# A change to a kernel

A Trainium2 kernel in raw Bass. Each change is traced through the code before it is run; then its result is given, and at the end why.

## The inputs

From the reference program:

~~~python
D_MODEL = 1024
BATCH = 1
SEQ = 512
DEPTH = 2
N_MIXERS = 2
RWKV_HEAD_SIZE = 64
RWKV_HEADS = D_MODEL // RWKV_HEAD_SIZE
DECAY_LORA = 64
AAA_LORA = 64
GATE_LORA = 160
GN_EPS = 64e-5
N_SHIFT_BRANCHES = 6
POOL_WINDOWS = (2, 4, 8, 16)
POOL_GROUPS = 4
POOL_GROUP_WIDTH = D_MODEL // POOL_GROUPS
PEER_HEADS = 8
N_KEYS = 128
N_EXPERTS = N_KEYS * N_KEYS
PEER_TOPK = 16
PEER_DK = 256
PEER_DK_HALF = PEER_DK // 2
PEER_BLOCK = 128
ALPHA = (2 * DEPTH) ** 0.25
BETA = (8 * DEPTH) ** -0.25
LN_EPS = 1e-5
N_MOD = 6
kernel_name = 'hybrid_rwkv7_pool_peer_deepnorm_adaln'
_drawn_inputs = setup_inputs
def setup_inputs(seed: int = 0) -> dict:
    key = jax.random.key(seed)
    ks = list(jax.random.split(key, 32))
    D = D_MODEL
    n_rwkv = (DEPTH + 1) // 2
    n_pool = DEPTH // 2
    H, N = RWKV_HEADS, RWKV_HEAD_SIZE
    return {
        'x': _normal(ks[0], (BATCH, SEQ, D), 1.0),
        'c': _normal(ks[1], (BATCH, D), 1.0),
        'ada_w': _normal(ks[2], (DEPTH, D, N_MOD * D), D ** -0.5),
        'ada_b': _normal(ks[3], (DEPTH, N_MOD * D), 0.02),
        'ln_g': 1.0 + _normal(ks[4], (DEPTH, 2, D), 0.05),
        'ln_b': _normal(ks[5], (DEPTH, 2, D), 0.02),
        'rw_mu': jax.random.uniform(ks[6], (n_rwkv, N_SHIFT_BRANCHES, D), jnp.float32),
        'rw_w_rkv': _normal(ks[7], (n_rwkv, 3, D, D), D ** -0.5),
        'rw_w0': jax.random.uniform(ks[8], (n_rwkv, D), jnp.float32, -6.0, -1.0),
        'rw_w1': _normal(ks[9], (n_rwkv, D, DECAY_LORA), 0.5 * D ** -0.5),
        'rw_w2': _normal(ks[10], (n_rwkv, DECAY_LORA, D), 0.5 * DECAY_LORA ** -0.5),
        'rw_a0': _normal(ks[11], (n_rwkv, D), 0.1),
        'rw_a1': _normal(ks[12], (n_rwkv, D, AAA_LORA), D ** -0.5),
        'rw_a2': _normal(ks[13], (n_rwkv, AAA_LORA, D), AAA_LORA ** -0.5),
        'rw_g1': _normal(ks[14], (n_rwkv, D, GATE_LORA), D ** -0.5),
        'rw_g2': _normal(ks[15], (n_rwkv, GATE_LORA, D), GATE_LORA ** -0.5),
        'rw_k_k': 0.85 + _normal(ks[16], (n_rwkv, D), 0.05),
        'rw_k_a': 1.0 + _normal(ks[17], (n_rwkv, D), 0.05),
        'rw_r_k': _normal(ks[18], (n_rwkv, H, N), 0.1),
        'rw_lnx_g': 1.0 + _normal(ks[19], (n_rwkv, D), 0.05),
        'rw_lnx_b': _normal(ks[20], (n_rwkv, D), 0.02),
        'rw_w_o': _normal(ks[21], (n_rwkv, D, D), BETA * D ** -0.5),
        'pl_w_in': _normal(ks[22], (n_pool, D, D), D ** -0.5),
        'pl_w_grp': _normal(ks[23], (n_pool, POOL_GROUPS, POOL_GROUP_WIDTH, POOL_GROUP_WIDTH), POOL_GROUP_WIDTH ** -0.5),
        'pl_scale': 1.0 + _normal(ks[24], (n_pool, D), 0.1),
        'pl_w_out': _normal(ks[25], (n_pool, D, D), BETA * D ** -0.5),
        'pe_w_q': _normal(ks[26], (DEPTH, D, PEER_HEADS * PEER_DK), D ** -0.5),
        'pe_keys': _normal(ks[27], (DEPTH, PEER_HEADS, 2, N_KEYS, PEER_DK_HALF), PEER_DK_HALF ** -0.5),
        'pe_u': _normal(ks[28], (DEPTH, N_EXPERTS, D), D ** -0.5),
        'pe_v': _normal(ks[29], (DEPTH, N_EXPERTS, D), BETA),
    }
def setup_inputs(seed=0):
    import zlib
    import numpy as np
    out = dict(_drawn_inputs(seed))
    spreads = {}
    factors = {'rw_w1': 2.95, 'rw_w2': 3.056, 'rw_a0': 3.197, 'rw_lnx_g': 3.126, 'rw_lnx_b': 4.54}
    for name, (base, spread) in spreads.items():
        noise = np.random.default_rng([zlib.crc32(name.encode()), seed]).standard_normal(out[name].shape)
        drawn = base * np.exp(spread * noise) if base else spread * noise
        out[name] = __import__('jax').numpy.asarray(drawn.astype(out[name].dtype))
    for name, factor in factors.items():
        out[name] = (out[name] * factor).astype(out[name].dtype)
    return out
~~~

## The kernel

This version passes the check below. Parts that the changes do not touch are left out, as marked.

~~~python
from contextlib import ExitStack
import concourse.bass as bass
from concourse import mybir
F32 = mybir.dt.float32
F32R = mybir.dt.float32r
U32 = mybir.dt.uint32
ALU = mybir.AluOpType
ACT = mybir.ActivationFunctionType
AX = mybir.AxisListType
P = 128
HEAD = 64
TOPK = 16
# ... lines 13 to 18 left out
LOG_DECAY = -float(2.718281828459045 ** -0.5)
# ... lines 20 to 51 left out
class Arena:
    def __init__(self, nc, prefix, offset, end):
        self.nc, self.prefix, self.offset, self.end = nc, prefix, offset, end
    def __call__(self, name, shape, dtype=F32):
        size = 4
        for n in shape[1:]:
            size *= n
        t = self.nc.alloc_sbuf_tensor_at(f"{self.prefix}_{name}", shape, dtype, offset=self.offset)
        self.offset += (size + 31) // 32 * 32
        assert self.offset <= self.end, f"{self.prefix}_{name} ends at {self.offset} of {self.end}"
        return t
def rows(ap):
    return ap.rearrange("(t p) d -> p t d", p=P)
FIRST_MODS = 2
BESIDE_PRODUCTS = DEPTH * N_MOD - FIRST_MODS
AT_COND, AT_BIAS = 88, 96
COLS = AT_BIAS + DEPTH * N_MOD * 8
SCAN_LEVELS = 5
# ... lines 70 to 76 stand in the diff
    return views
def turn_x(pe, const, x_sb, banks, x_loaded, x_turned, h_made):
    TT, KT = x_sb.shape[1], x_sb.shape[2] // P
    for k in range(KT):
        if k >= 2:
            pe.wait_ge(h_made, k - 1)
        for t in range(TT):
            if k == 0 and x_loaded is not None:
                pe.wait_ge(x_loaded[t], 16)
            mm = pe.transpose(banks[k % 2][:, t * P:(t + 1) * P], x_sb[:, t, k * P:(k + 1) * P], const["ident"][:])
        mm.then_inc(x_turned, 1)
def modulate(nc, dve, const, layer, which, banks, hT, at, x_turned, h_made):
    KT, S = hT.shape[1], 512
    for k in range(KT):
        dve.wait_ge(x_turned, k + 1)
        col = (layer * N_MOD + which) * KT + k
        shift, scale = const["modT"][:, col:col + 1], const["modT"][:, col + KT:col + KT + 1]
        nc.vector.tensor_scalar(hT[:, k, at:at + S], banks[k % 2][:, 0:S], scale, shift, ALU.mult,
                                ALU.add).then_inc(h_made, 1)
def phase_rwkv_products(nc, made, const, arena, rw, xT, p, cols_in, const_in, heads_in, scan_in, ada, mod_rows):
    with ExitStack() as ctx:
        sem = signals(nc, ctx, "rwp_", made, False)
        KT, S = xT.shape[1], xT.shape[2]
        D = KT * P
        TT = S // P
# ... lines 102 to 104 left out
        NH = D // HEAD
# ... lines 106 to 112 left out
        w = [w_own[:, n] for n in range(OWN)] + [rw["s"][:, n] for n in range(MORE)]
# ... lines 114 to 116 left out
        held = rw["held"]
        w1 = held[:, 0:KT * DL].rearrange("p (k e) -> p k e", e=DL)
        a1 = held[:, KT * DL:KT * (DL + AL)].rearrange("p (k e) -> p k e", e=AL)
        g1 = held[:, KT * (DL + AL):KT * (DL + AL + GL)].rearrange("p (k e) -> p k e", e=GL)
        NF = 4
        first_w = [rw[n][:].rearrange("p k s -> p (k s)")[:, 2 * D * b:2 * D * b + 2 * D].rearrange("p (m k q) -> p m k q", m=2, q=P)
# ... lines 123 to 125 left out
        mod_w = [rw[n][:, t] for n in ("g", "v") for t in range(NG)]
        NM = len(mod_w)
        mod_sum = [mod_acc[:], rw["aT"][:].rearrange("p k s -> p (k s)")[:, 0:D]]
# ... lines 129 to 172 left out
        def _(sp):
# ... lines 174 to 207 left out
            sp.dma_start(held[:, 0:scan_in.shape[1]], scan_in).then_inc(held_loaded, 16)
# ... lines 209 to 223 left out
        def _(dve):
# ... lines 225 to 289 left out
            for i, n in enumerate(xs_order):
# ... lines 291 to 298 left out
                if n == 3:
                    n16 = rw["n16"]
                    dve.wait_ge(norm_step, KT)
                    v.tensor_scalar(n16[:], norm_bank[0:NH, :], 1e-24, None, ALU.max).then_inc(norm_max, 1)
# ... lines 303 to 306 left out
            ch(v.reciprocal(n16[:], n16[:]))
# ... lines 308 to 445 left out
        def _(act):
            def take(n, out, func, width=P, bias=0.0):
                act.wait_ge(product_done, n + 1)
                nc.scalar.activation(out, ring[n % RING][0:width, :], func, bias=bias).then_inc(evacuated, 1)
            def take_v(j):
                half, t = divmod(j, TT)
                n = V0 + j if j < RING else V6 + j - RING
                take(n, rw["v"][:, t, half * HALF:(half + 1) * HALF], ACT.Copy)
            def take_gates(half):
                for t in range(TT):
                    take((GA, GB)[half] + t, rw["g"][:, t, half * HALF:(half + 1) * HALF], ACT.Copy)
            act.wait_ge(cols_loaded, 16)
            nc.scalar.activation(sig[:], cols[:, AT_COND:AT_BIAS], ACT.Sigmoid).then_inc(sig_made, 1)
            for m in range(KT):
                take(R0 + m, rw["rT"][:, m], ACT.Copy)
            for m in range(KT):
# ... lines 462 to 464 left out
                nc.scalar.activation(sq[:, m % 2], ring[(K0 + m) % RING], ACT.Square,
                                     scale=cols[:, 64 + m:65 + m]).then_inc(sq_made, 1)
                take(K0 + m, rw["kT"][:, m], ACT.Copy)
# ... lines 468 to 474 left out
            nc.scalar.activation(rw["n16"][:], rw["n16"][:], ACT.Sqrt).then_inc(norm_root, 1)
            for half in range(2):
                for t in range(TT):
                    take(S0 + half * TT + t, rw["s"][:, t, half * HALF:(half + 1) * HALF], ACT.Sigmoid)
# ... lines 479 to 485 left out
            for m in range(KT):
                take(A0 + m, rw["aT"][:, m], ACT.Sigmoid, bias=cols[:, 56 + m:57 + m])
def spread(cols, n):
    return cols.unsqueeze(2).to_broadcast([P, cols.shape[1], n])
def phase_rwkv_scan(nc, made, const, arena, rw, p, D, S, w_o, w_out):
    with ExitStack() as ctx:
        sem = signals(nc, ctx, "scan_", made, True)
        KT, TT = D // P, S // P
        NH = D // HEAD
        RH = NH // 2
        RT = RH * HEAD // P
        STREAMS, SH = 2, RH // 2
        RD = RH * HEAD
        H = HALF_P
        ROUNDS = 2 * TT
        CENTRE = -LOG_DECAY * P / 2
        LV = SCAN_LEVELS
        cols, ident = const["cols"], const["ident"]
        c_kk, c_ka, c_rk = cols[:, 64:72], cols[:, 72:80], cols[:, 80:88]
        held = scan_views(rw["held"])
        masks, pairs = held["masks"], held["pairs"]
        levels = held["levels"].rearrange("p (n q) -> p n q", q=H)
        n16, to_heads = rw["n16"], held["spread"][0:NH].rearrange("h (m q) -> h m q", q=P)
        half_of = [slice(0, H), slice(H, P)]
        other = [slice(H, P), slice(0, H)]
        AR = arena("AR", [P, KT, 2, P])
        BT, KS = arena("BT", [P, KT, P]), arena("KS", [P, KT, P])
        t0, t1 = arena("t0", [P, RT, P]), arena("t1", [P, RT, P])
        rkp = arena("rkp", [P, RT, P])
        state = arena("state", [P, KT, P])
        m4 = arena("m4", [P, 2, RH, 4 * P])
        tt = arena("tt", [P, 2, RH, H])
        zs = arena("zs", [P, RH, H])
        pm = arena("pm", [P, RH, H])
        inv = arena("inv", [P, RH, P])
        nat, factor = arena("nat", [P, 2, RT, P]), arena("factor", [P, RT, P])
        qs, us = arena("qs", [P, RD]), arena("us", [P, RD])
        yc, ysq = arena("yc", [P, RD]), arena("ysq", [P, RD])
        tb = ysq
        lnx_g, lnx_b = arena("lnx_g", [P, D]), arena("lnx_b", [P, D])
        omka, fac, rk_sum = arena("omka", [P, KT]), arena("fac", [P, 2, KT]), arena("rk_sum", [P, KT, 2])
        bonus, up, down = arena("bonus", [P, 3, RH]), arena("up", [P, 1]), arena("down", [P, 1])
        st1, st2 = arena("st1", [P, RH]), arena("st2", [P, RH])
        identR, eyeR = arena("identR", [P, P], F32R), arena("eyeR", [P, SH, H], F32R)
        XY = [ctx.enter_context(nc.psum_tensor(f"scan_xy{s}", [P, 2, 512], F32)) for s in range(STREAMS)]
# ... lines 531 to 537 stand in the diff
        rows_loaded, ready, rk_sum_made, eye_made = sem("rows_loaded"), sem("ready"), sem("rk_sum"), sem("eye")
        kk_made, factor_made, cum_done, nb_done = sem("kk"), sem("factor"), sem("cum"), sem("nb")
        exps_made, stage_made, rk_made, keys_made = sem("exps"), sem("stage"), sem("rk"), sem("keys")
        bonus_done, bonus_taken = sem("bonus"), sem("bonus_taken")
        gram_done, m4_made, pm_made = sem("gram"), sem("m4"), sem("pm")
        d_done, d_taken, last_taken = sem("d"), sem("d_taken"), sem("last_taken")
        z_done, zs_made = sem("z"), sem("zs")
        z6_done, z6_taken, x_done, x_taken = sem("z6"), sem("z6_taken"), sem("x"), sem("x_taken")
        nat_done, nat_taken = sem("nat"), sem("nat_taken")
        q_done, q_taken, u_done, u_taken = sem("q"), sem("q_taken"), sem("u"), sem("u_taken")
        y_done, ds_done, state_made = sem("y"), sem("ds"), sem("state")
        yc_made, sq_made, var_made, dev_made = sem("yc"), sem("sq"), sem("var"), sem("dev")
        rstd_made, y_finished = sem("rstd"), sem("y_finished")
        wo_loaded = [sem(f"wo{k}_loaded") for k in range(KT)]
        wo_rounded, wo_split = sem("wo_hi"), sem("wo_lo")
        block = ctx.enter_context(nc.Block())
        def where(K):
            return K % 2, K // 2, slice(RT * (K % 2), RT * (K % 2) + RT)
        def heads(t):
            return t.rearrange("p (h n) -> p h n", n=HEAD)
        def chunk(name, K):
            r, c, mine = where(K)
            return rw[name][:, mine, c * P:(c + 1) * P]
        def finish_y(eng, ch, K):
            r, c, mine = where(K)
            rd = slice(RD * r, RD * r + RD)
            ch(eng.tensor_tensor(heads(tb[:]), heads(rw["v"][:, c, rd]), spread(bonus[:, K % 3], HEAD), ALU.mult))
            ch(eng.tensor_tensor(heads(yc[:]), heads(yc[:]), spread(st2[:], HEAD), ALU.mult))
            ch(eng.tensor_tensor(tb[:], tb[:], lnx_b[:, rd], ALU.add))
            ch(eng.tensor_tensor(yc[:], yc[:], lnx_g[:, rd], ALU.mult))
            ch(eng.tensor_tensor(yc[:], yc[:], tb[:], ALU.add))
            eng.tensor_tensor(rw["g"][:, c, rd], rw["g"][:, c, rd], yc[:], ALU.mult).then_inc(y_finished, 1)
        @block.sync
        def _(sp):
            sp.dma_start(lnx_g[:], p["lnx_g"].partition_broadcast(P)).then_inc(rows_loaded, 16)
            sp.dma_start(lnx_b[:], p["lnx_b"].partition_broadcast(P)).then_inc(rows_loaded, 16)
            sp.wait_ge(rk_made, ROUNDS)
            sp.wait_ge(stage_made, ROUNDS)
            sp.wait_ge(cum_done, 2 * ROUNDS)
            for k in range(KT):
                sp.dma_start(w_o["raw"][:, k], w_out[k * P:(k + 1) * P, :]).then_inc(wo_loaded[k], 16)
        @block.gpsimd
        def _(pool):
            g = nc.gpsimd
            ch = Chain(pool, sem("pool"))
            def prepare_keys(K):
                r, c, mine = where(K)
                if K > 0:
                    pool.wait_ge(bonus_done, K)
                for m in range(RT):
                    n = RT * r + m
                    ins = g.tensor_scalar(t0[:, m], rw["kT"][:, n, c * P:(c + 1) * P], c_kk[:, n:n + 1], None, ALU.mult)
                ins.then_inc(kk_made, 1)
                if K > 0:
                    pool.wait_ge(stage_made, K)
                for m in range(RT):
                    n = RT * r + m
                    ins = g.tensor_scalar(factor[:, m], rw["aT"][:, n, c * P:(c + 1) * P], c_ka[:, n:n + 1], omka[:, n:n + 1],
                                          ALU.mult, ALU.add)
# ... lines 597 to 607 left out
            for K in range(ROUNDS):
                if K < ROUNDS - 1:
# ... lines 610 to 614 left out
                    finish_y(g, ch, K - 1)
                    pool.wait_ge(y_finished, K)
            for k in range(SPLIT_EARLY):
                pool.wait_ge(wo_rounded, k + 1)
                g.tensor_tensor(w_o["lo"][:, k], w_o["raw"][:, k], w_o["hi"][:, k].bitcast(F32), ALU.subtract).then_inc(wo_split, 1)
        @block.vector
        def _(dve):
            v = nc.vector
            ch = Chain(dve, sem("dve"))
            ch(v.tensor_scalar(omka[:], c_ka, -1.0, 1.0, ALU.mult, ALU.add))
            v.memset(up[:], CENTRE)
            v.memset(down[:], -CENTRE).then_inc(ready, 1)
            ch(v.memset(rk_sum[:], 0.0))
            ch(v.tensor_copy(rk_sum[0:H, :, 0], c_rk[0:H]))
            v.tensor_copy(rk_sum[H:P, :, 1], c_rk[H:P]).then_inc(rk_sum_made, 1)
            v.tensor_copy(identR[:], ident[:])
            v.tensor_copy(eyeR[:], held["eye"].unsqueeze(1).to_broadcast([P, SH, H])).then_inc(eye_made, 1)
# ... lines 632 to 638 stand in the diff
                ch(v.tensor_tensor(t1[:], t0[:], chunk("aT", K), ALU.mult))
            def make_stage(K):
                r, c, mine = where(K)
                dve.wait_ge(exps_made, 2 * K + 2)
                v.scalar_tensor_tensor(out=AR[:, mine, 0], in0=t0[:], scalar=-1.0, in1=AR[:, mine, 0], op0=ALU.mult, op1=ALU.mult)
                ch.send(v.tensor_tensor(BT[:, mine], t1[:], KS[:, mine], ALU.mult))
                v.tensor_tensor(AR[:, mine, 1], AR[:, mine, 1], chunk("rT", K), ALU.mult)
                dve.wait_ge(factor_made, 2 * K + 2)
                ch.wait()
                v.tensor_tensor(KS[:, mine], factor[:], KS[:, mine], ALU.mult).then_inc(stage_made, 1)
            def take_bonus(K):
                dve.wait_ge(bonus_done, K + 1)
                v.tensor_copy(bonus[:, K % 3], bonB[:, 0:RH]).then_inc(bonus_taken, 1)
            def take_gram(K, j):
                dve.wait_ge(gram_done, RH * K + (j // 2 * 2 + 2))
                v.tensor_tensor(m4[:, K % 2, j], G[j], masks, ALU.mult).then_inc(m4_made, 1)
            def take_pairs(K, s):
                mine = slice(SH * s, SH * s + SH)
                dve.wait_ge(m4_made, RH * K + SH * (s + 1))
                for h in range(2):
                    part = half_of[h]
                    ins = v.tensor_tensor(pm[part, mine], m4[part, K % 2, mine, part],
                                          pairs[part].unsqueeze(1).to_broadcast([H, SH, H]), ALU.mult)
                ins.then_inc(pm_made, 1)
            def take_level(K, n, s):
                dve.wait_ge(z_done, STREAMS * LV * K + STREAMS * n + (s + 1))
                v.tensor_tensor(zs[:, SH * s:SH * s + SH], zb[s], levels[:, n].unsqueeze(1).to_broadcast([P, SH, H]),
# ... lines 666 to 680 left out
            def add_state(K):
                r, c, mine = where(K)
                dve.wait_ge(ds_done, K + 1)
                ds = dsB[:, 0:RT * H].rearrange("p (m q) -> p m q", q=H)
                for h in range(2):
                    part = half_of[h]
                    ch.send(v.tensor_tensor(state[part, mine, part], state[part, mine, part], ds[part], ALU.add))
                ch.wait()
                v.tensor_tensor(state[:, mine], state[:, mine], spread(fac[:, K // 2 % 2, mine], P), ALU.mult).then_inc(state_made, 1)
            def round(K, coming, past):
                for s in range(STREAMS):
                    for j in range(SH * s, SH * s + SH):
                        take_gram(K, j)
                    take_pairs(K, s)
                    if s == 0:
                        take_bonus(K)
                if past:
                    centre_y(K - 1)
                for n in range(LV):
                    for s in range(STREAMS):
                        take_level(K, n, s)
                    if n == 0 and past:
                        take_variance(K - 1)
                    if n == 1 and past:
                        invert_deviation(K - 1)
                    if n == 1 and coming:
                        scale_keys(K + 1)
                        scale_products(K + 1)
                    if n == 4:
                        if coming:
                            make_stage(K + 1)
                        if past and K - 1 < ROUNDS - 2:
                            add_state(K - 1)
            scale_keys(0)
            scale_products(0)
            make_stage(0)
            dve.wait_ge(ready, 2)
            for K in range(ROUNDS):
                round(K, K < ROUNDS - 1, K > 0)
            K = ROUNDS - 1
            centre_y(K)
            take_variance(K)
            invert_deviation(K)
            dve.wait_ge(rstd_made, K + 1)
            finish_y(v, ch, K)
        @block.scalar
        def _(act):
            a = nc.scalar
            def decays(K, b):
                r, c, mine = where(K)
                ms, of = slice(RT // 2 * b, RT // 2 * b + RT // 2), slice(mine.start + RT // 2 * b, mine.start + RT // 2 * b + RT // 2)
                act.wait_ge(cum_done, 2 * K + (b + 1))
                if K >= 2:
                    act.wait_ge(y_done, K - 1)
# ... lines 735 to 744 stand in the diff
                if n < LV:
                    a.activation(tt[:, :, mine], tB[s], ACT.Copy).then_inc(d_taken, 1)
                    return
                a.activation(tt[0:H, 0, mine], tB[s][0:H, 0], ACT.Copy)
                a.activation(inv[0:H, mine, H:P], tB[s][0:H, 1], ACT.Copy)
                a.activation(inv[H:P, mine, 0:H], tB[s][H:P, 1], ACT.Copy).then_inc(last_taken, 1)
            def round_wo(k):
                act.wait_ge(wo_loaded[k], 16)
                a.activation(w_o["hi"][:, k], w_o["raw"][:, k], ACT.Copy).then_inc(wo_rounded, 1)
            def root_of_variance(K):
                act.wait_ge(var_made, K + 1)
                a.activation(st2[:], st2[:], ACT.Sqrt).then_inc(dev_made, 1)
            def take_u(K):
                act.wait_ge(u_done, K + 1)
                a.activation(us[:], uB, ACT.Copy).then_inc(u_taken, 1)
            def take_nat(K, b):
                act.wait_ge(nat_done, 2 * K + (b + 1))
                a.activation(nat[:, b].rearrange("p m q -> p (m q)"), natB, ACT.Copy).then_inc(nat_taken, 1)
# ... lines 763 to 772 stand in the diff
                    if n == 0 and past:
                        root_of_variance(K - 1)
                    if n == 2 and coming:
# ... lines 776 to 781 stand in the diff
                act.wait_ge(q_done, K + 1)
                a.activation(qs[:], qB, ACT.Copy).then_inc(q_taken, 1)
                for s in range(STREAMS):
                    act.wait_ge(z6_done, STREAMS * K + (s + 1))
                    a.activation(zs[0:H, SH * s:SH * s + SH], zb[s][0:H], ACT.Copy).then_inc(z6_taken, 1)
                for s in range(STREAMS):
                    act.wait_ge(x_done, STREAMS * K + (s + 1))
                    a.activation(inv[H:P, SH * s:SH * s + SH, H:P], zb[s][H:P], ACT.Copy).then_inc(x_taken, 1)
            act.wait_ge(ready, 1)
            decays(0, 0)
            decays(0, 1)
            act.wait_ge(ready, 2)
            for K in range(ROUNDS):
                round(K, K < ROUNDS - 1, K > 0)
            K = ROUNDS - 1
            take_u(K)
            act.wait_ge(yc_made, K + 1)
            a.activation(ysq[:], yc[:], ACT.Square).then_inc(sq_made, 1)
            root_of_variance(K)
        @block.tensor
# ... lines 802 to 820 stand in the diff
                if K >= 2:
                    pe.wait_ge(state_made, min(K - 1, ROUNDS - 2))
                for m in range(RT):
                    for h in range(2):
                        part = half_of[h]
                        mm = pe.matmul(bonB[part, 2 * m:2 * m + 2], rkp[:, m, part], rk_sum[:, RT * r + m], start=True, stop=True,
                                       skip_group_check=True)
                mm.then_inc(bonus_done, 1)
            def gram_pair(K, j):
                r, c, mine = where(K)
                m = RT * r + j // 2
                ar = [AR[part, m].rearrange("p b q -> p (b q)") for part in half_of]
                for i in range(2):
                    pe.matmul(G[j + i][:, 0:2 * P], BT[half_of[i], m], ar[i], start=True, stop=True)
                for i in range(2):
                    pe.matmul(G[j + i][:, 2 * P:4 * P], KS[half_of[i], m], ar[i], start=True, stop=True).then_inc(gram_done, 1)
            def begin(K, s):
                pe.wait_ge(m4_made, RH * K + SH * (s + 1))
                for b in range(2):
                    pe.matmul(XY[s][:, b, 0:SH * H], identR[:], eyeR[:].rearrange("p i q -> p (i q)"), start=True, stop=False,
                              skip_group_check=True)
                pe.wait_ge(pm_made, STREAMS * K + (s + 1))
                for i in range(SH):
                    j = SH * s + i
                    for h in range(2):
                        part = half_of[h]
                        pe.matmul(tB[s][part, 0, i], pm[part, j], ident[part, part], start=False, stop=True, skip_group_check=True)
                    for h in range(2):
                        part = half_of[h]
# ... lines 850 to 856 stand in the diff
                    for i in range(SH):
                        j = SH * s + i
                        for h in range(2):
                            part = half_of[h]
# ... lines 861 to 866 stand in the diff
                        j = SH * s + i
                        for h in range(2):
                            pe.matmul(tB[s][half_of[h], 0, i], tt[other[h], 1, j], zs[other[h], j], start=False, stop=True,
                                      skip_group_check=True)
                        for h in range(2):
                            mm = pe.matmul(tB[s][other[h], 1, i], zs[other[h], j], tt[other[h], 1, j], start=False, stop=True,
                                           skip_group_check=True)
                    mm.then_inc(d_done, 1)
            def join_lower(K):
                for s in range(STREAMS):
                    pe.wait_ge(last_taken, STREAMS * K + (s + 1))
                    for i in range(SH):
                        j = SH * s + i
                        mm = pe.matmul(zb[s][0:H, i], m4[0:H, K % 2, j, H:P], tt[0:H, 0, j], start=True, stop=True,
                                       skip_group_check=True)
                    mm.then_inc(z6_done, 1)
            def join_upper(K):
# ... lines 884 to 889 left out
            def make_q(K):
# ... lines 891 to 894 left out
                for q in range(RT):
                    m = RT * r + q
                    for h in range(2):
                        pe.matmul(qB[other[h], q * P:(q + 1) * P], AR[:, m, 0, half_of[h]], state[:, m], start=True, stop=False,
# ... lines 899 to 913 left out
            def make_nat(K, b):
                r, c, mine = where(K)
                if b == 0:
                    pe.wait_ge(u_taken, K + 1)
                else:
                    pe.wait_ge(nat_taken, 2 * K + 1)
                for q in range(RT):
                    mm = pe.transpose(natB[:, q * P:(q + 1) * P], (BT, KS)[b][:, RT * r + q], ident[:])
                mm.then_inc(nat_done, 1)
            def make_y(K):
                r, c, mine = where(K)
                b = K % 2
                pe.wait_ge(u_taken, K + 1)
                for q in range(RT):
                    m = RT * r + q
                    for h in range(2):
                        pe.matmul(yB[half_of[h], q * P:(q + 1) * P], AR[:, m, 1, half_of[h]], state[:, m], start=True, stop=False,
# ... lines 931 to 941 left out
            def make_ds(K):
                r, c, mine = where(K)
                pe.wait_ge(nat_taken, 2 * K + 2)
                for q in range(RT):
                    for h in range(2):
                        part, j = half_of[h], 2 * q + h
                        lo = (2 * (RT * r + q) + h) * HEAD
                        out = dsB[part, q * H:(q + 1) * H]
                        pe.matmul(out, nat[:, 0, q, part], us[:, j * HEAD:(j + 1) * HEAD], start=True, stop=False, skip_group_check=True)
                        mm = pe.matmul(out, nat[:, 1, q, part], v_at(c, lo, lo + HEAD), start=False, stop=True, skip_group_check=True)
                mm.then_inc(ds_done, 1)
            def round(K, coming, past):
                keeps = past and K - 1 < ROUNDS - 2
                sum_bonus(K)
                if past:
                    make_u(K - 1)
                gram_pair(K, 4)
                pe.wait_ge(m4_made, RH * K + SH)
                gram_pair(K, 6)
                begin(K, 0)
                if keeps:
                    make_nat(K - 1, 0)
                pe.wait_ge(bonus_taken, K + 1)
# ... lines 965 to 989 stand in the diff
                join_lower(K)
                join_upper(K)
            def first_grams(K):
                pe.wait_ge(stage_made, K + 1)
                if K > 0:
                    pe.wait_ge(last_taken, STREAMS * K)
                gram_pair(K, 0)
# ... lines 997 to 1005 stand in the diff
            K = ROUNDS - 1
            make_u(K)
            make_y(K)
def load_norm_rows(sp, kept, layer, which, mod_rows, ln_g, ln_b, loaded):
    D = ln_g.shape[0]
    g0 = (layer * N_MOD + 3 * which + 2) * D
    for name, row in (("gate", mod_rows[g0:g0 + D]), ("g_row", ln_g), ("b_row", ln_b)):
        sp.dma_start(kept[name][:], row.partition_broadcast(P)).then_inc(loaded, 16)
def norm_tiles(arena, sem, D, tiles):
    nt = dict(square=arena("square", [P, D]), eps=arena("eps", [P, 1]))
    nt.update({n: arena(n, [P, tiles]) for n in ("total", "mean", "sumsq", "dev")})
    nt.update({n: sem(n) for n in ("mean_made", "sq_made", "dev_made", "normed")})
    return nt
def norm_sum(nc, ch, nt, i, t, x, gate):
    v, D = nc.vector, nt["square"].shape[1]
    if i == 0:
# ... lines 1022 to 1026 left out
def norm_dev(nc, act, nt, i, t):
# ... lines 1028 to 1030 left out
    a.activation(nt["square"][:], t, ACT.Square, bias=mean, accum_out=sumsq).then_inc(nt["sq_made"], 1)
    act.wait_ge(nt["sq_made"], i + 1)
    a.activation(dev, sumsq, ACT.Sqrt, scale=1.0 / D, bias=nt["eps"][:]).then_inc(nt["dev_made"], 1)
# ... lines 1034 to 1043 left out
def phase_mixer_out(nc, made, const, arena, kept, y_rows, w, x, load_norm):
    with ExitStack() as ctx:
        sem = signals(nc, ctx, "out0_", made, False)
        xt, gate, g_row, b_row = kept["x"], kept["gate"], kept["g_row"], kept["b_row"]
        TT, D = xt.shape[1], xt.shape[2]
        KT, S = D // P, TT * P
# ... lines 1050 to 1118 left out
def phase_pool_mixer(nc, made, const, arena, base, kept, w_in, load_norm, p):
    with ExitStack() as ctx:
        sem = signals(nc, ctx, "pool_", made, False)
        xt, gate, g_row, b_row = kept["x"], kept["gate"], kept["g_row"], kept["b_row"]
        TT, D = xt.shape[1], xt.shape[2]
        KT, S = D // P, TT * P
# ... lines 1125 to 1139 left out
        scale_rows, scale = arena("scale_rows", [KT, P]), arena("scale", [P, KT])
# ... lines 1141 to 1147 left out
        scale_turned, scale_made, counted = sem("scale_turned"), sem("scale"), sem("counted")
# ... lines 1149 to 1154 left out
        def _(sp):
            sp.dma_start(scale_rows[:], p["scale"].rearrange("(k p) -> k p", p=P)).then_inc(scale_loaded, 16)
# ... lines 1157 to 1170 left out
        def _(pe):
# ... lines 1172 to 1177 left out
            def add_z(m, k):
                ms = slice(m * P, (m + 1) * P)
                for n, (a, b) in enumerate(((w_in["hi"][:, k, ms], hi[:, k]), (w_in["lo"][:, k, ms], hi[:, k]),
                                            (w_in["hi"][:, k, ms], lo[:, k]))):
# ... lines 1182 to 1215 left out
            for t in range(TT):
# ... lines 1217 to 1219 left out
                for k in range(KT):
# ... lines 1221 to 1223 left out
                    elif t == 1:
# ... lines 1225 to 1233 left out
        def _(act):
# ... lines 1235 to 1252 left out
            for m in range(KT):
                act.wait_ge(product_done, KT + m + 1)
                a.activation(hi[:, m], ring[m], ACT.Copy, scale=scale[:, m:m + 1]).then_inc(yhi_made, 1)
# ... lines 1256 to 1258 left out
        def _(dve):
# ... lines 1260 to 1280 left out
            v.tensor_copy(scale[:], cb[:, 0:KT]).then_inc(scale_made, 1)
# ... lines 1282 to 1289 left out
            for g, win in enumerate(POOL_WINDOWS):
# ... lines 1291 to 1293 left out
                elif g == 2:
# ... lines 1295 to 1310 left out
            for m in range(KT):
                dve.wait_ge(yhi_made, m + 1)
                v.scalar_tensor_tensor(out=lo[:, m], in0=ring[m], scalar=scale[:, m:m + 1], in1=hi[:, m].bitcast(F32),
# ... lines 1314 to 1322 left out
NU, NH, NL = 6, 3, 4
# ... lines 1324 to 1332 left out
def phase_peer(nc, made, const, arena, kept, pe_t, name, layer, w_q, keysT, uT, u_rows, v_tab, v_rows, mod_rows, w_dram, gelu_dram,
               load_norm, dst, w_next=None):
    with ExitStack() as ctx:
        sem = signals(nc, ctx, name + "_", made, True)
        x_sb = kept["x"]
        TT, D = x_sb.shape[1], x_sb.shape[2]
        KT, S = D // P, TT * P
# ... lines 1340 to 1445 left out
        with nc.Block() as block:
# ... lines 1447 to 1618 left out
            def _(act):
# ... lines 1620 to 1674 left out
                for e in range(ET):
# ... lines 1676 to 1687 left out
                    if e == AT_BLOCKS - EXP_AT:
                        act.wait_ge(all_less, 1)
                        a.activation(slots[:, 0], slots[:, 0], ACT.Exp).then_inc(exp_made, 1)
# ... lines 1691 to 1906 left out
def hybrid_trunk(nc, x, xT, ada, ln_g, ln_b, cols_in, const_in, heads_in, scan_in, rw_w_rkv, rw_w0, rw_w1, rw_w2, rw_a1, rw_a2,
# ... lines 1908 to 1910 left out
    S, D = x.shape
    KT, TT = D // P, S // P
# ... lines 1913 to 1926 left out
    rwa = area("rw")
    rw = {n: rwa(n, [P, KT, S]) for n in ("rT", "kT", "aT")}
    rw.update({n: rwa(n, [P, TT, D]) for n in ("s", "v", "g")})
    rw.update(n16=rwa("n16", [D // HEAD, S]), held=rwa("held", [P, 2304]))
    pr = dict(w0=rw_w0[0], w_rkv=rw_w_rkv[0], w1=rw_w1[0], w2=rw_w2[0], a1=rw_a1[0],
              a2=rw_a2[0], g1=rw_g1[0], g2=rw_g2[0], lnx_g=rw_lnx_g[0], lnx_b=rw_lnx_b[0])
    phase_rwkv_products(nc, first, const, area("rwp", rwa.offset), rw, xT, pr, cols_in, const_in, heads_in, scan_in, ada, mod_rows)
    w_o = dict(raw=area("woraw", fixed.offset)("w", [P, KT, D]), lo=area("wolo", fixed.offset)("w", [P, KT, D], F32R),
               hi=area("wohi", fixed.offset + 4 * KT * D)("w", [P, KT, D], F32R))
    phase_rwkv_scan(nc, first, const, area("scan", rwa.offset), rw, pr, D, S, w_o, rw_w_o[0])
# ... lines 1937 to 1940 left out
    phase_mixer_out(nc, second, const, late("out0", rwa.offset), kept, rw["g"], w_o, x, norm_loads(0, 0))
    pea = late("peer", fixed.offset)
    pe_t = dict(at=fixed.offset, hhi=pea("hhi", [P, KT, S], F32R), hlo=pea("hlo", [P, KT, S], F32R))
    E = pe_v.shape[0] // DEPTH
    def peer(layer, dst, w_next=None):
        return phase_peer(nc, second if layer == 0 else third, const, late(f"peer{layer}", pea.offset), kept, pe_t, f"peer{layer}", layer, pe_wqP[layer],
                          pe_keysT[layer], pe_uT[layer], pe_u, pe_v[layer * E:(layer + 1) * E], pe_v, mod_rows, w_dram, gelu_dram,
                          norm_loads(layer, 1), dst, w_next)
    w_in = peer(0, None, pl_w_in[0])
    pp = dict(w_grp=pl_w_grp[0], scale=pl_scale[0], w_out=pl_w_out[0])
    phase_pool_mixer(nc, third, const, late("pool", pea.offset), fixed.offset, kept, w_in, norm_loads(1, 0), pp)
    peer(1, out)
_INS = ["x", "xT", "ada", "ln_g", "ln_b", "cols", "const", "heads", "scan", "rw_w_rkv", "rw_w0", "rw_w1", "rw_w2", "rw_a1", "rw_a2",
        "rw_g1", "rw_g2", "rw_lnx_g", "rw_lnx_b", "rw_w_o", "pl_w_in", "pl_w_grp", "pl_scale", "pl_w_out",
        "pe_wqP", "pe_keysT", "pe_uT", "pe_u", "pe_v"]
def constants(np):
    p, q = np.arange(P)[:, None], np.arange(P)[None, :]
    half, j = p % HALF_P, np.arange(HALF_P)[None, :]
    one = lambda x: np.broadcast_to(x, np.broadcast_shapes(x.shape, (P, 1))).astype(np.float32)
# ... lines 1960 to 1966 stand in the diff
        levels.append(one((half // (2 * block) == j // (2 * block)) & (half % (2 * block) >= block) & (j % (2 * block) < block)))
    spread_ = np.concatenate([one((p < 16) & (p == 2 * m + q // HEAD)) for m in range(8)], 1)
    scan = np.concatenate([masks, sums, one(half == j), one((half % 2 == 0) & (j == half + 1))] + levels + [spread_], 1)
    return made, heads, scan
def laid_out(np, inputs):
    made = dict(inputs)
    of = lambda n: np.asarray(inputs[n])
    columns = lambda a: a.reshape(-1, P).T
    x, ada = of("x")[0], of("ada_w")
    made["xT"] = x.T.reshape(-1, P, x.shape[0]).transpose(1, 0, 2)
    made["ada"] = ada.reshape(DEPTH, -1, P, N_MOD, x.shape[1]).transpose(0, 3, 1, 2, 4).reshape(DEPTH * N_MOD, -1, P, x.shape[1])
    first = made["ada"][:FIRST_MODS].reshape(FIRST_MODS, -1, P, x.shape[1] // P, P).transpose(0, 3, 2, 1, 4)
    made["ada"] = np.concatenate([first.reshape(made["ada"][:FIRST_MODS].shape), made["ada"][FIRST_MODS:]])
    made["cols"] = np.concatenate([columns(of(n)) for n in ("rw_mu", "rw_w0", "rw_a0", "rw_k_k", "rw_k_a", "rw_r_k", "c", "ada_b")], 1)
    made["const"], made["heads"], made["scan"] = constants(np)
    w_q, keys, u = (np.asarray(inputs[n]) for n in ("pe_w_q", "pe_keys", "pe_u"))
    L, D, _ = w_q.shape
    H = keys.shape[1]
    made["pe_wqP"] = w_q.reshape(L, D // P, P, H, 2 * P).transpose(0, 3, 2, 1, 4)
    made["pe_keysT"] = keys.reshape(L, 2 * H, P, P).transpose(0, 3, 1, 2)
    made["pe_u"], made["pe_v"] = u.reshape(-1, D), of("pe_v").reshape(-1, D)
    made["pe_uT"] = u.reshape(L, -1, P, D // P, P).transpose(0, 1, 4, 3, 2)
    return made
def kernel(**inputs):
    import numpy as np
# ... lines 1992 to 1995 left out
    inputs = laid_out(np, inputs)
    for name in _INS:
        a = np.ascontiguousarray(inputs[name])
# ... lines 1999 to 2004 left out
~~~

## The check

Each version is built for the chip and then run in the instruction-level simulator with its race detector on. The run must end, and the outputs must be finite and agree with the reference within bounds. A version can fail by a data race, a semaphore race, a deadlock, NaN or inf, wrong values, a read of memory that it has not written, or a refusal by the build. The simulator fills memory that was never written with NaN and refuses most reads of bytes that still belong to an earlier tile.

## Change 1, to the kernel above

~~~diff
--- before.py
+++ after.py
@@ -70,7 +70,7 @@
 HALF_P = P // 2
 def scan_views(held):
     at, views = 0, {}
-    for name, n in (("masks", 4 * P), ("sums", 2 * P), ("eye", HALF_P), ("pairs", HALF_P), ("levels", SCAN_LEVELS * HALF_P),
+    for name, n in (("masks", 4 * P), ("sums", P), ("eye", HALF_P), ("pairs", HALF_P), ("levels", SCAN_LEVELS * HALF_P),
                     ("spread", 8 * P)):
         views[name] = held[:, at:at + n]
         at += n
@@ -531,7 +531,7 @@
         tB = [xy[:, :, 0:SH * H].rearrange("p b (i q) -> p b i q", q=H) for xy in XY]
         gB = ctx.enter_context(nc.psum_tensor("scan_g", [P, 4, 512], F32))
         zb = [gB[:, s, 0:SH * H].rearrange("p (i q) -> p i q", q=H) for s in range(STREAMS)]
-        cumB = gB[:, 2:4].rearrange("p b (m i q) -> p (b m) i q", m=2, i=2)
+        cumB = gB[:, 3].rearrange("p (m q) -> p m q", q=P)
         G = [XY[0][:, 0], XY[0][:, 1], XY[1][:, 0], XY[1][:, 1], gB[:, 0], gB[:, 1], XY[1][:, 0], XY[1][:, 1]]
         uB = qB = natB = gB[:, 2]
         yB = dsB = bonB = gB[:, 3]
@@ -632,7 +632,7 @@
             def scale_keys(K):
                 dve.wait_ge(kk_made, K + 1)
                 dve.wait_ge(nb_done, K + 1)
-                norms = gB[:, 3 if K > 0 else 0].rearrange("p (m q) -> p m q", q=P)
+                norms = gB[:, 2 if K > 0 else 0].rearrange("p (m q) -> p m q", q=P)
                 v.tensor_tensor(t0[:], t0[:], norms, ALU.mult).then_inc(keys_made, 1)
             def scale_products(K):
                 dve.wait_ge(keys_made, K + 1)
@@ -735,10 +735,11 @@
                     act.wait_ge(nat_done, 2 * (K - 1))
                 if K >= 4:
                     act.wait_ge(state_made, K - 3)
-                a.activation(AR[:, of, 0], cumB[:, ms, 1], ACT.Exp, scale=LOG_DECAY, bias=up[:])
-                a.activation(KS[:, of], cumB[:, ms, 0], ACT.Exp, scale=-LOG_DECAY, bias=down[:])
-                a.activation(AR[:, of, 1], cumB[:, ms, 0], ACT.Exp, scale=LOG_DECAY, bias=up[:])
-                a.activation(fac[:, K // 2 % 2, of], cumB[:, ms, 0, P - 1], ACT.Exp, scale=LOG_DECAY).then_inc(exps_made, 1)
+                a.activation(AR[:, of, 0, 0], cumB[:, ms, 0], ACT.Exp, scale=0.0, bias=up[:])
+                a.activation(AR[:, of, 0, 1:P], cumB[:, ms, 0:P - 1], ACT.Exp, scale=LOG_DECAY, bias=up[:])
+                a.activation(KS[:, of], cumB[:, ms], ACT.Exp, scale=-LOG_DECAY, bias=down[:])
+                a.activation(AR[:, of, 1], cumB[:, ms], ACT.Exp, scale=LOG_DECAY, bias=up[:])
+                a.activation(fac[:, K // 2 % 2, of], cumB[:, ms, P - 1], ACT.Exp, scale=LOG_DECAY).then_inc(exps_made, 1)
             def take_d(K, n, s):
                 act.wait_ge(d_done, STREAMS * (LV + 1) * K + STREAMS * n + (s + 1))
                 mine = slice(SH * s, SH * s + SH)
@@ -763,10 +764,11 @@
             def round(K, coming, past):
                 if past:
                     take_u(K - 1)
+                keeps = past and K - 1 < ROUNDS - 2
                 for s in range(STREAMS):
                     take_d(K, 0, s)
-                    if past and K - 1 < ROUNDS - 2:
-                        take_nat(K - 1, s)
+                    if keeps and s == 0:
+                        take_nat(K - 1, 0)
                 for n in range(LV):
                     for s in range(STREAMS):
                         take_d(K, n + 1, s)
@@ -776,6 +778,8 @@
                         decays(K + 1, 0)
                     if n == 3 and coming:
                         decays(K + 1, 1)
+                    if n == 3 and keeps:
+                        take_nat(K - 1, 1)
                     if not coming:
                         for k in range((KT + LV - 1) // LV * n, min((KT + LV - 1) // LV * (n + 1), KT)):
                             round_wo(k)
@@ -802,19 +806,18 @@
         def _(pe):
             def v_at(c, lo, hi):
                 return rw["v"][:, c, lo:hi]
-            def sum_decays(K, b):
+            def sum_decay(K, m):
                 r, c, mine = where(K)
-                for m in range(RT // 2 * b, RT // 2 * b + RT // 2):
-                    n = RT * r + m
-                    mm = pe.matmul(cumB[:, m].rearrange("p i q -> p (i q)"), rw["s"][:, c, n * P:(n + 1) * P], held["sums"],
-                                   start=True, stop=True)
-                mm.then_inc(cum_done, 1)
-            def spread_norms(K):
+                n = RT * r + m
+                mm = pe.matmul(cumB[:, m], rw["s"][:, c, n * P:(n + 1) * P], held["sums"], start=True, stop=True)
+                if m % 2 == 1:
+                    mm.then_inc(cum_done, 1)
+            def spread_norm(K, m):
                 r, c, mine = where(K)
-                for m in range(RT):
-                    mm = pe.matmul(gB[:, 3 if K > 0 else 0, m * P:(m + 1) * P], to_heads[:, RT * r + m], n16[:, c * P:(c + 1) * P],
-                                   start=True, stop=True)
-                mm.then_inc(nb_done, 1)
+                mm = pe.matmul(gB[:, 2 if K > 0 else 0, m * P:(m + 1) * P], to_heads[:, RT * r + m], n16[:, c * P:(c + 1) * P],
+                               start=True, stop=True)
+                if m == RT - 1:
+                    mm.then_inc(nb_done, 1)
             def sum_bonus(K):
                 r, c, mine = where(K)
                 pe.wait_ge(rk_made, K + 1)
@@ -850,7 +853,7 @@
                         mm = pe.matmul(tB[s][other[h], 1, i], ident[part, part], pm[part, j], start=False, stop=True,
                                        skip_group_check=True)
                 mm.then_inc(d_done, 1)
-            def level(K, n):
+            def level(K, n, coming, past):
                 before = STREAMS * LV * K + STREAMS * n
                 for s in range(STREAMS):
                     pe.wait_ge(d_taken, before + (s + 1))
@@ -861,6 +864,10 @@
                             mm = pe.matmul(zb[s][other[h], i], m4[part, K % 2, j, part], tt[part, 0, j], start=True, stop=True,
                                            skip_group_check=True)
                     mm.then_inc(z_done, 1)
+                if n == 1 and coming:
+                    spread_norm(K + 1, RT - 1)
+                if n == 2 and coming:
+                    sum_decay(K + 1, 2)
                 for s in range(STREAMS):
                     pe.wait_ge(zs_made, before + (s + 1))
                     for i in range(SH):
@@ -965,25 +972,31 @@
                 if past:
                     make_y(K - 1)
                 begin(K, 1)
-                if keeps:
-                    make_nat(K - 1, 1)
                 for n in range(LV):
-                    level(K, n)
+                    level(K, n, coming, past)
                     if n == 0 and coming:
+                        if keeps:
+                            pe.wait_ge(nat_taken, 2 * K - 1)
+                        elif past:
+                            pe.wait_ge(u_taken, K)
+                        for m in range(RT - 1):
+                            spread_norm(K + 1, m)
+                    if n == 1 and coming:
                         if past:
                             pe.wait_ge(yc_made, K)
-                        spread_norms(K + 1)
-                    if n == 1 and coming:
-                        if keeps:
-                            pe.wait_ge(nat_taken, 2 * K)
-                        sum_decays(K + 1, 0)
+                        sum_decay(K + 1, 0)
+                        sum_decay(K + 1, 1)
                     if n == 2 and coming:
+                        sum_decay(K + 1, 3)
+                    if n == 3 and keeps:
                         pe.wait_ge(keys_made, K + 2)
-                        sum_decays(K + 1, 1)
+                        make_nat(K - 1, 1)
                 if coming:
                     pe.wait_ge(exps_made, 2 * K + 4)
                 if keeps:
                     make_ds(K - 1)
+                elif coming:
+                    pe.wait_ge(keys_made, K + 2)
                 make_q(K)
                 if coming:
                     first_grams(K + 1)
@@ -997,9 +1010,10 @@
                 gram_pair(K, 2)
             pe.wait_ge(rk_sum_made, 1)
             pe.wait_ge(eye_made, 1)
-            sum_decays(0, 0)
-            sum_decays(0, 1)
-            spread_norms(0)
+            for m in range(RT):
+                sum_decay(0, m)
+            for m in range(RT):
+                spread_norm(0, m)
             first_grams(0)
             for K in range(ROUNDS):
                 round(K, K < ROUNDS - 1, K > 0)
@@ -1960,7 +1974,7 @@
     heads = np.concatenate([one(np.arange(16)[None, :] == 2 * m + p // HEAD) for m in range(8)], 1)
     made = np.concatenate([one(p == q), np.ones((P, P), np.float32), np.broadcast_to(q, (P, P)).astype(np.float32)], 1)
     masks = np.concatenate([one(q > p), one(q >= p), one(q > p), one(q >= p)], 1)
-    sums = np.concatenate([one(q >= p), one(q > p)], 1)
+    sums = one(q >= p)
     levels = []
     for n in range(1, SCAN_LEVELS + 1):
         block = 1 << n
~~~

### Trace

1. Hunks in order.
- `scan_views`: "sums" shrinks from 2P to P columns of `held`; later views shift.
- `cumB` moves from gB banks 2–3 to bank 3 alone, as [P, 4, P].
- `scale_keys`: `norms` moves from bank 3 to bank 2 for K > 0.
- `decays`: five activations instead of four; a shifted read replaces the exclusive sums.
- ACT `round`: `take_nat(K-1, 1)` moves to n == 3.
- PE: `sum_decay` and `spread_norm` per m, `cum_done` at odd m, `nb_done` at m = 3.
- `level` gains single matmuls between its halves.
- PE `round`: `make_nat(K-1, 1)` moves behind level 3; waits are rearranged.
- PE prologue: eight single calls.
- Host `sums`: one mask.

2. Sizes. D = 1024 gives KT = 8, NH = 16, RH = 8, RT = 4, SH = 4, TT = 4 and ROUNDS = 8. The views take 512 + 128 + 64 + 64 + 320 + 1024 = 2112 columns, and the host array concatenates the same 2112 in the same order. `held[:, 0:scan_in.shape[1]]` loads exactly those, within 2304. `cumB[:, m]` is 128 fp32 columns, and four fill one 2 KiB bank. Closed.

3. Values. The old second half was the sum over p < q. That equals the inclusive sum at q − 1, which `AR[:, of, 0, 1:P]` from `cumB[:, ms, 0:P - 1]` gives. At q = 0 the sum is 0, and `scale=0.0, bias=up[:]` gives exp(CENTRE), about exp(38.8), finite because `cumB[:, ms, 0]` is written and finite. Input and output are [P, 2] there, [P, 2, 127] in the next, then [P, 2, 128] twice and [P, 2]. All are PSUM reads and SBUF writes by ScalarE, which is legal. Closed.

4. Counts. `cum_done` rises at m = 1 and m = 3, so twice per K; `decays(K, b)` waits for 2K + b + 1 and reads m = 2b, 2b + 1. `nb_done` rises once per K, and the reader waits for K + 1. The SP wait of `2 * ROUNDS` = 16 is met. Closed.

5. Bank 2 in round K. PE order is `make_u(K-1)`, `make_nat(K-1, 0)`, then after level 0 a wait `nat_taken >= 2K-1`, which is exactly `take_nat(K-1, 0)`. Three norms follow, and the fourth goes inside level 1. DVE reads after `nb_done >= K+2`. `make_nat(K-1, 1)` waits `keys_made >= K+2`, the increment of that read. `make_q` follows `make_ds`, which waits `nat_taken >= 2K`. At K = 0 nothing has used bank 2, and `elif coming` waits `keys_made >= 2` before `make_q`. The branch `elif past` never runs: coming means K ≤ 6, and then past implies keeps. Closed for K = 0, 3 and 7.

6. Does the later `make_nat` deadlock? `decays(K+1, 0)` waits `nat_done >= 2K` (K+1 ≥ 2), and that count now comes behind level 3. ACT stands there after `take_d(K, 3, s)`. Level 3 on PE needs `d_taken` from exactly those two copies, plus `zs_made` from DVE. DVE reaches `take_level(K, 3)` after `scale_keys` and `scale_products`, which need `nb_done` from level 1 and Pool's `kk_made`. `invert_deviation` comes after ACT's `root_of_variance` at n == 0. PE therefore issues `make_nat(K-1, 1)` before level 4, and ACT goes on to `take_d(K, 4)`. At K = 6 the wait is 12, and `make_nat(5, 1)` makes the twelfth. No cycle.

7. Is KS overwritten before the late transpose reads it? K+1 and K−1 share a half, and ACT writes KS only after `nat_done >= 2K`. Closed by that wait.

8. Bank 3 before the sums. `sum_decay(K+1, 0)` waits `yc_made >= K`, the same wait that formerly guarded the norms in this bank; the body of `centre_y` is left out. `make_ds` and the next `sum_bonus` come after `exps_made >= 2K+4`. Closed at these ends.

9. Bank 3 among the sums. Formerly m = 0, 1 lay in bank 2 and m = 2, 3 in bank 3, so the first half could be read while the second was written. Now all four share bank 3. Can PE write m = 2 or 3 while ACT reads m = 0, 1? Middle round, K = 3: `sum_decay(4, 2)` precedes the d matmuls of level 2, and `take_d(3, 3, s)` waits for those. `sum_decay(4, 3)` precedes `make_nat(2, 1)`, and `decays(4, 0)` waits `nat_done >= 6`, made there. The Trainium skill says matmuls complete in program order. Ordered for every K ≥ 1.

10. K = 0. `decays(1, 0)` skips the `K >= 2` block. It starts after `take_d(0, 3, 1)` and `cum_done >= 3`, which m = 1 raised. `sum_decay(1, 2)` lies before the d matmuls, so it is ordered. `sum_decay(1, 3)` comes behind level 2 with no wait on ACT, and no wait of ACT covers it. The copies in `take_d` probably delay ACT past it, but no semaphore orders the pair in bank 3.

11. Prologue. PE runs `sum_decay(0, 0)` to `sum_decay(0, 3)` back to back, with no wait between. Increment 1 of `cum_done` rides on m = 1. ACT waits `ready >= 1`, then in `decays(0, 0)` only `cum_done >= 1`. DVE raises `ready` in its third instruction, before `rk_sum_made` and `eye_made`, for which PE waits before its first sum, so ACT is likely waiting already.
When m = 1 completes, PE streams m = 2 and m = 3 into columns 256–511 of bank 3 on all 128 partitions. ACT meanwhile reads columns 0–255 of the same bank and partitions with four activations that read the sums, plus the `fac` read. `decays(0, 1)` alone waits for `cum_done >= 2`.

12. Do disjoint columns save it? The Trainium skill's PSUM page says a TensorE write against a ScalarE read on one bank × quadrant raises `PSUM_COLLISION`, disjoint columns included, and that hardware does not arbitrate. It asks for a guard by bank, not by address. The bytes do not overlap, so a detector that goes only by bytes would be silent. The check's data race includes a bank conflict, and here the accesses overlap in time at the first use.

13. Other prologue banks: `spread_norm(0, m)` writes bank 0, read by DVE after `nb_done`; `first_grams(0)` writes XY banks after `stage_made >= 1`. `gram_pair(0, 4)` writes bank 0 later still. No further fault.

14. Weighing. Arithmetic, counts, bank 2 and deadlock all close. Two unordered same-bank pairs remain: the prologue's `sum_decay(0, 2)` and `sum_decay(0, 3)` against `decays(0, 0)`, met first and overlapping on the likely schedule, and `sum_decay(1, 3)` against `decays(1, 0)`. The forecast is a PSUM bank conflict in bank 3 at the start of the scan; the remaining doubt is that the columns are disjoint.

Verdict before the run: it fails with a data race (chance of passing: 30 in 100).

### Result

The version failed with a data race.

~~~text
PsumBankConflict: PSUM bank conflict (core 0): Activation READ(scan_g) and the earlier PE WRITE(scan_g) both use PSUM bank 7, partitions 0-31, and nothing orders them: the earlier instruction is PE instruction #365 and engine Activation is only synchronized with PE instructions through #363.
Prior Instruction I-3030 :  PE Matmult out=[dt.float32@scan_g_set+1920:[[2048, 128], [1, 128]]] in=[dt.float32@rw_held_61_set+512:[[2304, 128], [1, 128]], dt.float32@rw_s_57_set+384:[[4096, 128], [1, 128]]] start_tensor_calc=True stop_tensor_calc=True tile_size=(128, 128) tile_position=(0, 0)  update:S[scan_cum]++1
Current Instruction I-2517 : ACT Activation wait:S[scan_cum]>=1 out=[dt.float32@scan_AR_1619_set:[[2048, 128], [256, 2]]] in=[dt.float32@scan_g_set+1536:[[2048, 128], [128, 2]], dt.float32@scan_up_1643_set:[[1, 128], [1, 1]], 0, 0] func=ActivationFunctionType.Exp 
~~~

## Trying a fix

Step 11 found this fault: the earlier write is `sum_decay(0, 3)`, PE #365, at 1920 = 1536 + 3 * 128; the reader in `decays(0, 0)` is ordered through #363, `m = 1`. Waiting for both `cum_done` increments in `decays` also mends step 10's pair.

~~~diff
--- before.py
+++ after.py
@@ -730,5 +730,5 @@
                 r, c, mine = where(K)
                 ms, of = slice(RT // 2 * b, RT // 2 * b + RT // 2), slice(mine.start + RT // 2 * b, mine.start + RT // 2 * b + RT // 2)
-                act.wait_ge(cum_done, 2 * K + (b + 1))
+                act.wait_ge(cum_done, 2 * K + 2)
                 if K >= 2:
                     act.wait_ge(y_done, K - 1)
~~~

Count 2K + 2 rides on the fourth sum, so every bank 3 read in `decays` follows all four writes. In a round, `sum_decay(K + 1, 3)` comes right after level 2 with no wait on ACT between, while ACT reaches `decays(K + 1, 0)` after copying that level's results; no cycle arises. Bytes and increments are unchanged. The remaining risk is a second conflict in bank 2 or 3 that rests on left-out lines. Chance of passing: 88 in 100.

The patched version passed the check.

The run confirms that waiting for both increments in `decays` clears the reported conflict and that none shows behind it in the simulator; the patched version was not run on a chip. The patch cures the fault. For `b == 1` the wait is unchanged. It gives up only the overlap of the first half's exponentials with the last two sums, and keeps the change whole. The alternative is one increment per K, on m = 3, with the counts that `decays` and SP wait for adjusted.

## Why change 1 failed

Before the change the first half's sums lay in bank 2 and the second half's in bank 3, so a wait per half sufficed. The deciding rule is on the Trainium skill's PSUM page: guard by bank × quadrant, not by address. By that page an overlap on a chip raises `PSUM_COLLISION`, and colliding reads mostly return wrong data. The failing version was not run on a chip here.

The trace in hindsight. The forecast was right. Steps 10 and 11 hold, and step 11 decided it. Step 12's doubt, that a detector going by bytes would be silent, is settled: the columns are disjoint and the check still objects by bank. The second pair of step 10, `sum_decay(1, 3)` against `decays(1, 0)`, is not shown by the failing run. The patched version orders it too, since `decays(1, 0)` then waits for `cum_done >= 4`, raised by m = 3. Step 10's remark that the `take_d` copies probably delay ACT, and step 11's that ACT is likely waiting already, were guesses about timing. Step 8 left the body of `centre_y` open.

To carry over. When a change packs regions that had separate PSUM banks into one bank, check every matmul that writes that bank on the partition quadrants that another engine reads, not only those writing the columns read. Each must be ordered against the read: either the reader's wait covers the matmul, or the matmul waits for the read.
